# Score banks of the NSA selected and window branches: two heads of a pair share one PSUM bank for short key ranges

A Trainium2 kernel in Tile, reviewed for correctness before it was run.

## The reference

~~~python
import math
import jax, jax.numpy as jnp
from jax import lax
import numpy as np
D_MODEL = 1024
BATCH = 1
SEQ = 512
DEPTH = 2
RET_HEADS = 4
RET_DK = 128
RET_DV = 128
RET_CHUNK = 128
ROPE_BASE = 10000.0
NSA_HEADS = 8
NSA_KV_GROUPS = 2
NSA_HPG = NSA_HEADS // NSA_KV_GROUPS
NSA_HD = 64
CMP_BLOCK = 32
CMP_STRIDE = 16
SLC_BLOCK = 64
N_SELECT = 8
FORCED_LOCAL = 2
FORCE_BONUS = 1.0e4
WINDOW = 512
Q_BLOCK = 128
HGRN_HEADS = 8
HGRN_DK = D_MODEL // HGRN_HEADS
HGRN_DV = D_MODEL // HGRN_HEADS
HGRN_CHUNK = 64
D_FF = -(-8 * D_MODEL // (3 * 256)) * 256
EPS = 1e-6
EVEN_SIZES = ([RET_HEADS * RET_DK] * 2 + [RET_HEADS * RET_DV] * 2 + [NSA_HEADS * NSA_HD]
              + [NSA_KV_GROUPS * NSA_HD] * 6 + [3 * NSA_HEADS])
EVEN_IN = sum(EVEN_SIZES)
EVEN_MIX = RET_HEADS * RET_DV + NSA_HEADS * NSA_HD
ODD_SIZES = [HGRN_HEADS * HGRN_DK] * 2 + [HGRN_HEADS * HGRN_DV] * 2
ODD_IN = sum(ODD_SIZES)
ODD_MIX = HGRN_HEADS * HGRN_DV
N_EVEN = (DEPTH + 1) // 2
N_ODD = DEPTH // 2
kernel_name = "retnet_nsa_hgrn2_hybrid_trunk"
def _split(a, sizes):
    return jnp.split(a, list(np.cumsum(sizes)[:-1]), axis=-1)
def rmsnorm(x, g):
    xf = x.astype(jnp.float32)
    y = xf * lax.rsqrt(jnp.mean(xf * xf, axis=-1, keepdims=True) + EPS)
    return (y * g.astype(jnp.float32)).astype(x.dtype)
def rotary(x):
    S, d = x.shape[-2], x.shape[-1]
    half = d // 2
    inv = ROPE_BASE ** (-jnp.arange(half, dtype=jnp.float32) / half)
    ang = jnp.arange(S, dtype=jnp.float32)[:, None] * inv[None, :]
    cos, sin = jnp.cos(ang), jnp.sin(ang)
    x1, x2 = x[..., :half], x[..., half:]
    return jnp.concatenate([x1 * cos - x2 * sin, x1 * sin + x2 * cos], axis=-1)
def masked_softmax(s, mask):
    s = jnp.where(mask, s, -jnp.inf)
    m = jnp.max(s, axis=-1, keepdims=True)
    m = jnp.where(jnp.isfinite(m), m, 0.0)
    p = jnp.exp(s - m)
    return p / jnp.maximum(jnp.sum(p, axis=-1, keepdims=True), 1e-30)
def retention_chunkwise(q, k, v):
    B, H, S, dk = q.shape
    dv = v.shape[-1]
    C = min(RET_CHUNK, S)
    NC = S // C
    log_gamma = jnp.log(1.0 - 2.0 ** (-5.0 - jnp.arange(H, dtype=jnp.float32)))
    q = q.reshape(B, H, NC, C, dk)
    k = k.reshape(B, H, NC, C, dk)
    v = v.reshape(B, H, NC, C, dv)
    idx = jnp.arange(C, dtype=jnp.float32)
    diff = idx[:, None] - idx[None, :]
    causal = diff >= 0
    dmat = jnp.where(causal, jnp.exp(log_gamma[:, None, None] * jnp.where(causal, diff, 0.0)), 0.0)
    scores = jnp.einsum('bhncd,bhnsd->bhncs', q, k) * dmat[None, :, None]
    o_inner = jnp.einsum('bhncs,bhnse->bhnce', scores, v)
    k_dec = k * jnp.exp(log_gamma[:, None] * (C - 1 - idx)[None, :])[None, :, None, :, None]
    chunk_kv = jnp.einsum('bhncd,bhnce->nbhde', k_dec, v)
    gamma_c = jnp.exp(log_gamma * C)[None, :, None, None]
    def step(state, kv):
        return gamma_c * state + kv, state
    _, r_prev = lax.scan(step, jnp.zeros((B, H, dk, dv), jnp.float32), chunk_kv)
    q_dec = q * jnp.exp(log_gamma[:, None] * (idx + 1.0)[None, :])[None, :, None, :, None]
    o_cross = jnp.einsum('bhncd,nbhde->bhnce', q_dec, r_prev)
    return (o_inner + o_cross).reshape(B, H, S, dv)
def nsa_compress(kv, pos_emb, w1, w2):
    B, G, S, d = kv.shape
    r = CMP_BLOCK // CMP_STRIDE
    parts = kv.reshape(B, G, S // CMP_STRIDE, CMP_STRIDE, d)
    n = S // CMP_STRIDE - r + 1
    blocks = jnp.concatenate([parts[:, :, j:j + n] for j in range(r)], axis=3)
    flat = (blocks + pos_emb.astype(jnp.float32)).reshape(B, G, n, CMP_BLOCK * d)
    return jax.nn.gelu(flat @ w1.astype(jnp.float32)) @ w2.astype(jnp.float32)
def nsa_attention(q, k_cmp, v_cmp, k_slc, v_slc, k_win, v_win, gates):
    B, G, HPG, S, d = q.shape
    scale = d ** -0.5
    n_cmp = k_cmp.shape[2]
    n_slc = S // SLC_BLOCK
    n_sel = min(N_SELECT, n_slc)
    cs = np.arange(n_cmp) * CMP_STRIDE
    ce = cs + CMP_BLOCK - 1
    ss = np.arange(n_slc) * SLC_BLOCK
    se = ss + SLC_BLOCK - 1
    overlap = jnp.asarray(((cs[:, None] <= se[None, :]) & (ce[:, None] >= ss[None, :])).astype(np.float32))
    cmp_end = jnp.asarray(ce.astype(np.int32))
    ks_blocks = k_slc.reshape(B, G, n_slc, SLC_BLOCK, d)
    vs_blocks = v_slc.reshape(B, G, n_slc, SLC_BLOCK, d)
    kw_pad = jnp.pad(k_win, ((0, 0), (0, 0), (WINDOW, 0), (0, 0)))
    vw_pad = jnp.pad(v_win, ((0, 0), (0, 0), (WINDOW, 0), (0, 0)))
    bi = jnp.arange(B)[:, None, None, None]
    gi = jnp.arange(G)[None, :, None, None]
    jblk = jnp.arange(n_slc)
    offs = jnp.arange(SLC_BLOCK)
    def block(i):
        q0 = i * Q_BLOCK
        t = q0 + jnp.arange(Q_BLOCK)
        qb = lax.dynamic_slice_in_dim(q, q0, Q_BLOCK, axis=3)
        s_c = jnp.einsum('bghqd,bgnd->bghqn', qb, k_cmp) * scale
        p_c = masked_softmax(s_c, cmp_end[None, :] <= t[:, None])
        o_c = jnp.einsum('bghqn,bgnd->bghqd', p_c, v_cmp)
        imp = jnp.einsum('bgqn,nj->bgqj', jnp.sum(p_c, axis=2), overlap)
        bt = (t // SLC_BLOCK)[:, None]
        valid_s = jblk[None, :] <= bt
        forced = (jblk[None, :] == 0) | ((bt - jblk[None, :] >= 0) & (bt - jblk[None, :] < FORCED_LOCAL))
        score = jnp.where(valid_s, imp + jnp.where(forced, FORCE_BONUS, 0.0), -1e30)
        _, idx = lax.top_k(score, n_sel)
        kg = ks_blocks[bi, gi, idx].reshape(B, G, Q_BLOCK, n_sel * SLC_BLOCK, d)
        vg = vs_blocks[bi, gi, idx].reshape(B, G, Q_BLOCK, n_sel * SLC_BLOCK, d)
        kpos = (idx[..., None] * SLC_BLOCK + offs).reshape(B, G, Q_BLOCK, n_sel * SLC_BLOCK)
        s_s = jnp.einsum('bghqd,bgqkd->bghqk', qb, kg) * scale
        p_s = masked_softmax(s_s, (kpos <= t[None, None, :, None])[:, :, None])
        o_s = jnp.einsum('bghqk,bgqkd->bghqd', p_s, vg)
        kw = lax.dynamic_slice_in_dim(kw_pad, q0, WINDOW + Q_BLOCK, axis=2)
        vw = lax.dynamic_slice_in_dim(vw_pad, q0, WINDOW + Q_BLOCK, axis=2)
        spos = q0 - WINDOW + jnp.arange(WINDOW + Q_BLOCK)
        dist = t[:, None] - spos[None, :]
        valid_w = (dist >= 0) & (dist < WINDOW) & (spos[None, :] >= 0)
        s_w = jnp.einsum('bghqd,bgkd->bghqk', qb, kw) * scale
        o_w = jnp.einsum('bghqk,bgkd->bghqd', masked_softmax(s_w, valid_w), vw)
        gb = lax.dynamic_slice_in_dim(gates, q0, Q_BLOCK, axis=4)[..., None]
        return gb[0] * o_c + gb[1] * o_s + gb[2] * o_w
    out = lax.map(block, jnp.arange(S // Q_BLOCK))
    return jnp.transpose(out, (1, 2, 3, 0, 4, 5)).reshape(B, G * HPG, S, d)
def retention_nsa_mixer(h, w_in, w_out, pos_k, w1_k, w2_k, pos_v, w1_v, w2_v):
    B, S, _ = h.shape
    proj = (h @ w_in).astype(jnp.float32)
    (rq, rk, rv, rg, nq, kc, vc, ks, vs, kw, vw, ng) = _split(proj, EVEN_SIZES)
    heads = lambda a, n: jnp.transpose(a.reshape(B, S, n, -1), (0, 2, 1, 3))
    q_r = rotary(heads(rq, RET_HEADS))
    k_r = rotary(heads(rk, RET_HEADS)) * RET_DK ** -0.5
    o_r = retention_chunkwise(q_r, k_r, heads(rv, RET_HEADS))
    mu = jnp.mean(o_r, axis=-1, keepdims=True)
    var = jnp.mean(jnp.square(o_r - mu), axis=-1, keepdims=True)
    o_r = (o_r - mu) * lax.rsqrt(var + 1e-5)
    o_r = jnp.transpose(o_r, (0, 2, 1, 3)).reshape(B, S, RET_HEADS * RET_DV) * jax.nn.silu(rg)
    q_n = jnp.transpose(nq.reshape(B, S, NSA_KV_GROUPS, NSA_HPG, NSA_HD), (0, 2, 3, 1, 4))
    kvh = lambda a: jnp.transpose(a.reshape(B, S, NSA_KV_GROUPS, NSA_HD), (0, 2, 1, 3))
    k_cmp = nsa_compress(kvh(kc), pos_k, w1_k, w2_k)
    v_cmp = nsa_compress(kvh(vc), pos_v, w1_v, w2_v)
    gates = jnp.transpose(jax.nn.sigmoid(ng).reshape(B, S, 3, NSA_KV_GROUPS, NSA_HPG), (2, 0, 3, 4, 1))
    o_n = nsa_attention(q_n, k_cmp, v_cmp, kvh(ks), kvh(vs), kvh(kw), kvh(vw), gates)
    o_n = jnp.transpose(o_n, (0, 2, 1, 3)).reshape(B, S, NSA_HEADS * NSA_HD)
    mixed = jnp.concatenate([o_r, o_n], axis=-1).astype(h.dtype)
    return mixed @ w_out
def hgrn2_chunkwise(q, k, v, log_f):
    B, H, S, dk = q.shape
    dv = v.shape[-1]
    C = min(HGRN_CHUNK, S)
    NC = S // C
    to_chunks = lambda a: jnp.moveaxis(a.reshape(B, H, NC, C, a.shape[-1]), 2, 0)
    causal = jnp.tril(jnp.ones((C, C), dtype=bool))[:, :, None]
    def step(state, xs):
        qc, kc, vc, gc = xs
        b = jnp.cumsum(gc, axis=2)
        diff = b[:, :, :, None, :] - b[:, :, None, :, :]
        decay = jnp.exp(jnp.where(causal, diff, -jnp.inf))
        attn = jnp.sum(qc[:, :, :, None, :] * decay * kc[:, :, None, :, :], axis=-1)
        o = (jnp.einsum('bhnm,bhme->bhne', attn, vc)
             + jnp.einsum('bhnd,bhde->bhne', qc * jnp.exp(b), state))
        b_last = b[:, :, -1:, :]
        new_state = (jnp.exp(b_last[:, :, 0, :])[..., None] * state
                     + jnp.einsum('bhmd,bhme->bhde', kc * jnp.exp(b_last - b), vc))
        return new_state, o
    _, o = lax.scan(step, jnp.zeros((B, H, dk, dv), jnp.float32),
                    (to_chunks(q), to_chunks(k), to_chunks(v), to_chunks(log_f)))
    return jnp.moveaxis(o, 0, 2).reshape(B, H, S, dv)
def hgrn2_mixer(h, w_in, w_out, norm_g, lb):
    B, S, _ = h.shape
    proj = (h @ w_in).astype(jnp.float32)
    qp, fp, ip, gp = _split(proj, ODD_SIZES)
    heads = lambda a: jnp.transpose(a.reshape(B, S, HGRN_HEADS, -1), (0, 2, 1, 3))
    lb = jnp.maximum(lb, 0.0)
    log_f = jnp.logaddexp(jnp.log(lb), jnp.log1p(-lb) + jax.nn.log_sigmoid(fp))
    k = (1.0 - lb) * jax.nn.sigmoid(-fp)
    q = jax.nn.silu(qp) * HGRN_DK ** -0.5
    o = hgrn2_chunkwise(heads(q), heads(k), heads(ip), heads(log_f))
    o = o * lax.rsqrt(jnp.mean(o * o, axis=-1, keepdims=True) + EPS) * norm_g.astype(jnp.float32)
    o = jnp.transpose(o, (0, 2, 1, 3)).reshape(B, S, ODD_MIX) * jax.nn.sigmoid(gp)
    return o.astype(h.dtype) @ w_out
def swiglu(h, w1, w3, w2):
    return (jax.nn.silu(h @ w1) * (h @ w3)) @ w2
def setup_inputs(seed: int = 0) -> dict:
    key = jax.random.key(seed)
    ks = jax.random.split(key, 20)
    nrm = lambda k, shape, s: jax.random.normal(k, shape, jnp.float32) * s
    return {
        "x": nrm(ks[0], (BATCH, SEQ, D_MODEL), 1.0),
        "norm_mix_g": 1.0 + nrm(ks[1], (DEPTH, D_MODEL), 0.05),
        "norm_ffn_g": 1.0 + nrm(ks[2], (DEPTH, D_MODEL), 0.05),
        "final_norm_g": 1.0 + nrm(ks[3], (D_MODEL,), 0.05),
        "even_w_in": nrm(ks[4], (N_EVEN, D_MODEL, EVEN_IN), D_MODEL ** -0.5),
        "even_w_out": nrm(ks[5], (N_EVEN, EVEN_MIX, D_MODEL), EVEN_MIX ** -0.5),
        "cmp_pos_k": nrm(ks[6], (N_EVEN, CMP_BLOCK, NSA_HD), 0.1),
        "cmp_w1_k": nrm(ks[7], (N_EVEN, CMP_BLOCK * NSA_HD, NSA_HD), (CMP_BLOCK * NSA_HD) ** -0.5),
        "cmp_w2_k": nrm(ks[8], (N_EVEN, NSA_HD, NSA_HD), NSA_HD ** -0.5),
        "cmp_pos_v": nrm(ks[9], (N_EVEN, CMP_BLOCK, NSA_HD), 0.1),
        "cmp_w1_v": nrm(ks[10], (N_EVEN, CMP_BLOCK * NSA_HD, NSA_HD), (CMP_BLOCK * NSA_HD) ** -0.5),
        "cmp_w2_v": nrm(ks[11], (N_EVEN, NSA_HD, NSA_HD), NSA_HD ** -0.5),
        "odd_w_in": nrm(ks[12], (N_ODD, D_MODEL, ODD_IN), D_MODEL ** -0.5),
        "odd_w_out": nrm(ks[13], (N_ODD, ODD_MIX, D_MODEL), ODD_MIX ** -0.5),
        "hgrn_norm_g": 1.0 + nrm(ks[14], (N_ODD, HGRN_DV), 0.05),
        "hgrn_lb_logits": nrm(ks[15], (N_ODD, HGRN_HEADS * HGRN_DK), 1.0),
        "ffn_w1": nrm(ks[16], (DEPTH, D_MODEL, D_FF), D_MODEL ** -0.5),
        "ffn_w3": nrm(ks[17], (DEPTH, D_MODEL, D_FF), D_MODEL ** -0.5),
        "ffn_w2": nrm(ks[18], (DEPTH, D_FF, D_MODEL), D_FF ** -0.5),
    }
def reference(x, norm_mix_g, norm_ffn_g, final_norm_g, even_w_in, even_w_out,
              cmp_pos_k, cmp_w1_k, cmp_w2_k, cmp_pos_v, cmp_w1_v, cmp_w2_v,
              odd_w_in, odd_w_out, hgrn_norm_g, hgrn_lb_logits,
              ffn_w1, ffn_w3, ffn_w2):
    lb_sm = jax.nn.softmax(hgrn_lb_logits.astype(jnp.float32), axis=0)
    lb_all = jnp.cumsum(lb_sm, axis=0) - lb_sm[0:1]
    for layer in range(DEPTH):
        h = rmsnorm(x, norm_mix_g[layer])
        j = layer // 2
        if layer % 2 == 0:
            mix = retention_nsa_mixer(h, even_w_in[j], even_w_out[j],
                                      cmp_pos_k[j], cmp_w1_k[j], cmp_w2_k[j],
                                      cmp_pos_v[j], cmp_w1_v[j], cmp_w2_v[j])
        else:
            mix = hgrn2_mixer(h, odd_w_in[j], odd_w_out[j], hgrn_norm_g[j], lb_all[j])
        x = x + mix.astype(x.dtype)
        h = rmsnorm(x, norm_ffn_g[layer])
        x = x + swiglu(h, ffn_w1[layer], ffn_w3[layer], ffn_w2[layer]).astype(x.dtype)
    return rmsnorm(x, final_norm_g)
_drawn_inputs = setup_inputs
def setup_inputs(seed=0):
    import zlib
    import numpy as np
    out = dict(_drawn_inputs(seed))
    spreads = {}
    factors = {'cmp_pos_k': 21.451}
    for name, (base, spread) in spreads.items():
        noise = np.random.default_rng([zlib.crc32(name.encode()), seed]).standard_normal(out[name].shape)
        drawn = base * np.exp(spread * noise) if base else spread * noise
        out[name] = __import__('jax').numpy.asarray(drawn.astype(out[name].dtype))
    for name, factor in factors.items():
        out[name] = (out[name] * factor).astype(out[name].dtype)
    return out
~~~

## The kernel before

This version passed the check below.

Parts that the change does not touch are left out, as marked.

~~~python
import math
from contextlib import ExitStack
import numpy as np
import concourse.bass as bass
import concourse.tile as tile
from concourse import mybir
from concourse._compat import with_exitstack
from concourse.masks import make_identity
F32 = mybir.dt.float32
FR = mybir.dt.float32r
BF = mybir.dt.bfloat16
U8 = mybir.dt.uint8
AF = mybir.ActivationFunctionType
ALU = mybir.AluOpType
AX = mybir.AxisListType
PSUM = bass.MemoryType.PSUM
S = 512
D = 1024
KT = D // 128
DFF = 2816
NF = DFF // 128
EPS = 1e-6
NEG = -1e30
LEVELS = [1, 2, 4, 8, 16, 32, 64]
@with_exitstack
def trunk(ctx, tc, t_in, out):
    nc = tc.nc
    main = ctx.enter_context(tc.tile_pool(name="main", bufs=1))
    wp = ctx.enter_context(tc.tile_pool(name="wp", bufs=2))
    big = ctx.enter_context(tc.tile_pool(name="big", bufs=1))
    tmp = ctx.enter_context(tc.tile_pool(name="tmp", bufs=4))
    small = ctx.enter_context(tc.tile_pool(name="small", bufs=8))
    ps = ctx.enter_context(tc.tile_pool(name="ps", bufs=1, space=PSUM))
    mm = nc.tensor.matmul
    def bank(tag, name):
        bufs = {"mm": 2, "sc": 3, "tr": 2, "oo": 1}[tag]
        return ps.tile([128, 512], F32, name=name, tag=tag, bufs=bufs)
    def slab(i, name, dt=F32):
        return big.tile([128, 4, 512], dt, name=name, tag=f"B{i}")
    def cell(i, name, dt=F32):
        return big.tile([128, 512], dt, name=name, tag=f"c{i}")
    def temp(name, dt=F32):
        return tmp.tile([128, 512], dt, name=name, tag="t")
# ... lines 44 to 53 left out
    xall = main.tile([128, KT, S], F32, name="xall")
    xT = [xall[:, k, :] for k in range(KT)]
    hh = [wp.tile([128, S], FR, name=f"hh{k}", tag=f"hh{k}", bufs=1) for k in range(KT)]
    hl = [wp.tile([128, S], FR, name=f"hl{k}", tag=f"hl{k}", bufs=1) for k in range(KT)]
    gains = main.tile([128, 5, KT], F32, name="gains")
    wfirst = [cell(20 + k, f"wfirst{k}") for k in range(KT)]
    nc.sync.dma_start(out=gains, in_=t_in["gains"])
    for k in range(KT):
        (nc.sync if k else nc.scalar).dma_start(out=xT[k], in_=t_in["xT"][k * 128:(k + 1) * 128, :])
        nc.sync.dma_start(out=wfirst[k], in_=t_in["w_first"][k])
    ones = main.tile([128, 128], F32, name="ones")
    nc.vector.memset(ones, 1.0)
    idle = bank("oo", "idle")
    for j in range(9):
        mm(idle[:, 0:128], ones, ones, start=True, stop=True)
    ident = main.tile([128, 128], F32, name="ident")
    make_identity(nc, ident)
    identb = main.tile([128, 128], BF, name="identb")
    nc.vector.tensor_copy(identb, ident)
    cmask = main.tile([128, 128], F32, name="cmask")
    nc.gpsimd.memset(cmask, 0.0)
    nc.gpsimd.affine_select(out=cmask, in_=cmask, pattern=[[-1, 128]], compare_op=ALU.is_ge,
                            fill=NEG, base=0, channel_multiplier=1)
    cmaskb = main.tile([128, 128], BF, name="cmaskb")
    nc.vector.tensor_copy(cmaskb, cmask)
    onesr = main.tile([128, 128], FR, name="onesr")
    nc.scalar.copy(onesr, ones)
    mhalf = main.tile([128, 8], F32, name="mhalf")
    nc.vector.memset(mhalf, -0.5)
    lo_eng = [nc.vector]
    def load_split(src, n, name, raw=None):
        if raw is None:
            raw = wp.tile([128, 1024], F32, name=f"raw_{name}", tag="raw", bufs=2)
# ... lines 87 to 89 left out
        for c in range(0, n, 512):
            m = min(512, n - c)
            part = raw[c // 512][:, :m]
            hi = wp.tile([128, 512], FR, name=f"whi_{name}_{c}", tag="whi", bufs=5)
            nc.scalar.copy(hi[:, :m], part)
            lo = wp.tile([128, 512], FR, name=f"wlo_{name}_{c}", tag="wlo", bufs=5)
            lo_eng[c // 512 % len(lo_eng)].tensor_tensor(out=lo[:, :m], in0=part, in1=hi[:, :m].bitcast(F32),
                                                         op=ALU.subtract)
            halves.append((hi, lo))
        return halves
    def accumulate(o, ws, width, xs, first, last, j0=0):
        n = len(xs)
        for j, (xh, xl) in enumerate(xs):
            hi, lo = ws[(j0 + j) * width // 512]
            c = (j0 + j) * width % 512
            wh, wl = hi[:, c:c + width], lo[:, c:c + width]
            mm(o, wh, xh, start=first and j == 0, stop=False)
            mm(o, wh, xl, start=False, stop=False)
            mm(o, wl, xh, start=False, stop=last and j == n - 1)
    def project(src, name, width=128, tag="mm"):
        o = bank(tag, f"p_{name}")
        ws = load_split(src, KT * width, name)
        accumulate(o[:width, :], ws, width, list(zip(hh, hl)), True, True)
        return o
    def project_steps(src, name, then):
# ... lines 115 to 123 left out
    def split(dst_h, dst_l, src, eng=None):
        nc.scalar.copy(dst_h, src)
        (eng or nc.vector).tensor_tensor(out=dst_l, in0=src, in1=dst_h.bitcast(F32), op=ALU.subtract)
    class Norm:
        def __init__(self, which, operands=True):
            self.which, self.operands, self.R = which, operands, None
            self.acc = main.tile([128, S], F32, name=f"acc{which}", tag="acc", bufs=1)
# ... lines 131 to 134 left out
        def operand(self, k):
            g = gains[:, self.which, k:k + 1]
            nc.scalar.activation(out=hh[k], in_=xT[k], func=AF.Copy, scale=g)
            nc.vector.scalar_tensor_tensor(out=hl[k], in0=xT[k], scalar=g, in1=hh[k].bitcast(F32),
                                           op0=ALU.mult, op1=ALU.subtract)
        def square(self, k, cs=slice(0, S), eng=None):
            w = self.which
            if k == 0:
                nc.scalar.activation(out=self.acc, in_=xT[k], func=AF.Square)
                return
            if k < KT - 1:
                sq = temp(f"sq{w}_{k}")
                nc.scalar.activation(out=sq, in_=xT[k], func=AF.Square)
                (eng or nc.gpsimd).tensor_tensor(out=self.acc, in0=self.acc, in1=sq, op=ALU.add)
                return
            if cs.start == 0:
                self.last = temp(f"sq{w}_{k}")
            nc.scalar.activation(out=self.last[:, cs], in_=xT[k][:, cs], func=AF.Square)
            if self.operands:
                nc.vector.tensor_tensor(out=self.acc[:, cs], in0=self.acc[:, cs], in1=self.last[:, cs], op=ALU.add)
        def scale(self, k, cs):
            g = gains[:, self.which, k:k + 1]
            if k == KT - 1:
                nc.vector.tensor_scalar(out=xT[k][:, cs], in0=xT[k][:, cs], scalar1=g, scalar2=None, op0=ALU.mult)
            else:
                nc.scalar.activation(out=xT[k][:, cs], in_=xT[k][:, cs], func=AF.Copy, scale=g)
        def sums(self, c0=0, c1=4):
            w = self.which
            p = bank("tr", f"ss{w}_{c0}")
            for c in range(c0, c1):
                cb = slice(c * 128, (c + 1) * 128)
                mm(p[:, c:c + 1], self.acc[:, cb], ones[:, 0:1], start=True, stop=self.operands)
                if not self.operands:
                    mm(p[:, c:c + 1], self.last[:, cb], ones[:, 0:1], start=False, stop=True)
            ms = small.tile([128, 4], F32, name=f"ms{w}_{c0}", tag="ms", bufs=4)
            nc.vector.tensor_scalar(out=ms[:, c0:c1], in0=p[:, c0:c1], scalar1=1.0 / D, scalar2=EPS,
                                    op0=ALU.mult, op1=ALU.add)
            r = small.tile([128, 4], F32, name=f"r{w}_{c0}", tag="r", bufs=4)
            nc.gpsimd.tensor_tensor(out=r[:, c0:c1], in0=ms[:, c0:c1], in1=mhalf[:, c0:c1], op=ALU.pow)
            return r
        def spread(self, r):
            w = self.which
            p = bank("tr", f"rb{w}")
            for c in range(4):
                mm_last = mm(p[:, c * 128:(c + 1) * 128], r[:, c:c + 1].to_broadcast([128, 128]), ident,
                             start=True, stop=True)
            self.R = main.tile([128, S], F32, name=f"R{w}", tag="R", bufs=1)
            nc.scalar.copy(self.R, p)
# ... lines 183 to 186 left out
    def residual_out(wsrc, k0, k1, xs, norm, name, tail=None):
        for m in range(KT):
            o = bank("sc" if m % 2 else "mm", f"{name}{m}")
            ws = []
            for c0 in range(k0, k1, 8):
                n = min(8, k1 - c0)
                ws.append((c0, n, load_split(wsrc[m, :, c0 * 128:(c0 + n) * 128], n * 128, f"{name}{m}_{c0}")))
            parts = [slice(0, S)] if tail is None or m < KT - 1 else [slice(0, 256), slice(256, 512)]
            for cs in parts:
                for c0, n, w in ws:
                    accumulate(o[:, cs], w, 128, [(a[:, cs], b[:, cs]) for a, b in xs[c0:c0 + n]],
                               c0 == k0, c0 + n == k1)
                nc.vector.tensor_tensor(out=xT[m][:, cs], in0=o[:, cs], in1=xT[m][:, cs], op=ALU.add)
                if norm is not None:
                    norm.take(m, cs)
                    if tail is not None:
                        norm.scale(m, cs)
                if len(parts) > 1:
                    tail(cs)
    def ffn(layer, norm, norm_next, tail=None):
# ... lines 207 to 212 left out
        for f0, f1 in ((0, NF // 2), (NF // 2, NF)):
            for f in range(f0, f1):
                a = project(w13[layer, 2 * f], f"a{layer}_{f}")
                R = norm.R if norm.R is not None else norm.factor()
                b = project(w13[layer, 2 * f + 1], f"b{layer}_{f}", tag="sc")
                ta = temp(f"ta{layer}_{f}")
                nc.vector.tensor_tensor(out=ta, in0=a, in1=R, op=ALU.mult)
                nc.scalar.activation(out=ta, in_=ta, func=AF.Silu)
                g = temp(f"g{layer}_{f}")
                nc.vector.tensor_tensor(out=g, in0=b, in1=ta, op=ALU.mult)
                nc.gpsimd.tensor_tensor(out=g, in0=g, in1=R, op=ALU.mult)
                split(*gs[f], g)
            end = f1 == NF
            residual_out(w2[layer], f0, f1, gs, norm_next if end else None, f"y{layer}_{f0}_", tail if end else None)
    n0 = Norm(0)
    w0 = t_in["w_in0"]
    qa0 = slab(0, "qa0", FR)
    QA = [[qa0[:, t, :] for t in range(4)], [cell(t, f"qa1_{t}", FR) for t in range(4)]]
    KA, VV = slab(2, "ka", FR), slab(3, "vv", FR)
    KB = slab(4, "kb", FR)
    cosR, sinR, dmat, qdec = (cell(j, n) for j, n in ((6, "cosR"), (7, "sinR"), (10, "dmat"), (11, "qdec")))
    kc2 = [cell(24 + j, f"kc2_{j}") for j in range(4)]
    cw1 = [cell(20 + j, f"cw1_{j}").rearrange("p (j e) -> p j e", j=8) for j in range(4)]
    first = [bank("mm", "p_c0"), bank("mm", "p_c1"), bank("sc", "p_k0"), bank("sc", "p_k1")]
    for k in range(KT):
        n0.operand(k)
# ... lines 239 to 241 left out
    for k in range(KT):
        n0.square(k, eng=nc.vector)
    pv = [project(w0[4], "v0", tag="sc")]
    r0 = n0.sums()
    pv.append(bank("oo", "p_v1"))
    ws = load_split(w0[5], D, "v1")
    for k in range(KT):
        if k == KT // 2:
            spread = n0.spread(r0)
        with tc.issue_after(spread) if k >= KT // 2 else ExitStack():
            accumulate(pv[1], ws, 128, [(hh[k], hl[k])], k == 0, k == KT - 1, k)
    R0 = n0.R
    for j in range(4):
        nc.sync.dma_start(out=cw1[j].rearrange("p j e -> p (j e)"), in_=t_in["cmp_w1"][:, j * 512:(j + 1) * 512])
    cw2 = main.tile([64, 192], F32, name="cw2")
    nc.sync.dma_start(out=cw2, in_=t_in["cmp_w2"])
    cpos = main.tile([128, 2, 16], F32, name="cpos")
    nc.sync.dma_start(out=cpos, in_=t_in["cmp_pos"])
    cmpmask = main.tile([128, 4, 32], F32, name="cmpmask")
# ... lines 261 to 277 left out
    def parts(name, src):
        hi, lo = (tmp.tile([128, 512], FR, name=f"{name}{x}", tag="PT", bufs=4) for x in "hl")
        split(hi, lo, src)
        return hi, lo
    for br in range(2):
        kf = temp(f"kf{br}")
        nc.vector.tensor_tensor(out=kf, in0=first[2 + br], in1=R0, op=ALU.mult)
        for part, dst in zip(parts(f"kf{br}", kf), (KA, KB)):
            for g in range(2):
                for h in range(2):
                    nc.sync.dma_start(out=dst[h * 64:h * 64 + 64, 2 * br + g, :].bitcast(F32),
                                      in_=part[g * 64:g * 64 + 64].bitcast(F32))
    VVr = VV.rearrange("p (b g) (c h d) -> p b g c h d", b=2, h=2, d=64)
    for br in range(2):
        p = pv[br]
        vf = temp(f"vf{br}")
        nc.vector.tensor_tensor(out=vf, in0=p, in1=R0, op=ALU.mult)
        pt = bank("tr", f"vt_{br}")
        for c in range(4):
            nc.tensor.transpose(pt[:, c * 128:(c + 1) * 128], vf[:, c * 128:(c + 1) * 128], ident)
        src = pt.rearrange("p (c g d) -> p g c d", c=4, g=2)
        nc.scalar.copy(VVr[:, br, :, :, 0, :], src)
        nc.vector.tensor_tensor(out=VVr[:, br, :, :, 1, :], in0=src, in1=VVr[:, br, :, :, 0, :].bitcast(F32),
                                op=ALU.subtract)
    kca = main.tile([128, 2, 32], FR, name="kca")
    kcb = main.tile([128, 2, 32], FR, name="kcb")
    vc = main.tile([96, 2, 128], FR, name="vc")
    for z in (kca.rearrange("p g n -> p (g n)"), kcb.rearrange("p g n -> p (g n)"),
              vc.rearrange("p g d -> p (g d)")):
        nc.scalar.activation(out=z, in_=ones[:z.shape[0], 0:1].to_broadcast(list(z.shape)), func=AF.Copy, scale=0.0)
    for s in range(2):
        ph = bank("sc", f"h1_{s}")
        for half in range(2):
            x = cell(12 + 2 * s + half, f"xkv{s}{half}")[:, 0:496].rearrange("p (j g i) -> p j g i", j=8, g=2)
# ... lines 312 to 317 left out
            for j in range(8):
                mm(ph[:64, 0:62], cw1[2 * s + half][:, j, :], x[:, j].rearrange("p g i -> p (g i)"),
                   start=half == 0 and j == 0, stop=half == 1 and j == 7)
        xs_ = small.tile([64, 62], F32, name=f"gx{s}", tag="gx", bufs=2)
        nc.scalar.copy(xs_, ph[:64, 0:62])
        u = small.tile([64, 62], F32, name=f"gu{s}", tag="gu", bufs=2)
        nc.vector.tensor_tensor(out=u, in0=xs_, in1=xs_, op=ALU.mult)
        nc.vector.tensor_scalar(out=u, in0=u, scalar1=0.044715, scalar2=1.0, op0=ALU.mult, op1=ALU.add)
        nc.vector.tensor_tensor(out=u, in0=u, in1=xs_, op=ALU.mult)
        nc.scalar.activation(out=u, in_=u, func=AF.Tanh, scale=math.sqrt(2.0 / math.pi))
        nc.vector.tensor_scalar(out=u, in0=u, scalar1=0.5, scalar2=0.5, op0=ALU.mult, op1=ALU.add)
        nc.vector.tensor_tensor(out=u, in0=u, in1=xs_, op=ALU.mult)
        po = bank("sc", f"h2_{s}")
        if s == 0:
            mm(po[:, 0:62], cw2[:, 0:128], u, start=True, stop=True)
            for g in range(2):
                src = po[:, g * 31:g * 31 + 31]
                nc.scalar.copy(kca[:, g, 0:31], src)
                nc.vector.tensor_tensor(out=kcb[:, g, 0:31], in0=src, in1=kca[:, g, 0:31].bitcast(F32),
                                        op=ALU.subtract)
        else:
            for g in range(2):
                mm(po[:31, g * 64:g * 64 + 64], u[:, g * 31:g * 31 + 31], cw2[:, 128:192], start=True, stop=True)
            src = po[:31, 0:128].rearrange("p (g d) -> p g d", g=2)
            for r in (0, 32):
# ... lines 343 to 345 left out
    graw = wp.tile([128, 1024], F32, name="raw_ng", tag="raw", bufs=2)[:, 0:256]
    nc.sync.dma_start(out=graw, in_=t_in["w_ng"])
    gw = wp.tile([128, 512], FR, name="gw", tag="whi", bufs=5).rearrange("p (k two n) -> p k two n", two=2, n=32)
# ... lines 349 to 352 left out
    for k in range(KT):
        mm(p[:64, :], gw[:, k].rearrange("p two n -> p (two n)"), hh[k], start=k == 0, stop=k == KT - 1)
        if k < KT - 1:
            mm(p[:32, :], gw[:, k, 0, :], hl[k], start=False, stop=False)
        if k == KT - 2:
            mm(p[:32, :], gw[:, k + 1, 0, :], hl[k + 1], start=False, stop=False)
    tg = temp("tg")
    nc.scalar.copy(tg[:32, :], p[32:64, :])
    nc.vector.tensor_tensor(out=tg[:32, :], in0=p[:32, :], in1=tg[:32, :], op=ALU.add)
    nc.vector.tensor_tensor(out=tg[:32, :], in0=tg[:32, :], in1=R0[:32, :], op=ALU.mult)
    gates = main.tile([128, 4, 32], F32, name="gates")
    pt = bank("tr", "ngt")
    for c in range(4):
        nc.tensor.transpose(pt[:, c * 32:(c + 1) * 32], tg[:32, c * 128:(c + 1) * 128], ident[:32, :32])
    nc.scalar.activation(out=gates.rearrange("p a b -> p (a b)"), in_=pt[:, 0:128], func=AF.Sigmoid)
    for t in range(4):
        p = project(w0[6 + t], f"nq{t}")
        qf = temp(f"qf{t}")
        nc.vector.scalar_tensor_tensor(out=qf, in0=p, scalar=0.125, in1=R0, op0=ALU.mult, op1=ALU.mult)
        for i, part in enumerate(parts(f"qf{t}", qf)):
            for g in range(2):
                h = g ^ i
                nc.sync.dma_start(out=QA[g][t][h * 64:h * 64 + 64].bitcast(F32),
                                  in_=part[g * 64:g * 64 + 64].bitcast(F32))
    Y = slab(1, "y0")
    AHEAD = 2
    turn = [-1]
    def nsa(i):
        n = (i + 1) * 128
        qs = slice(i * 128, n)
        pc = tmp.tile([128, 8, 32], F32, name=f"pc{i}", tag="pc", bufs=1)
        nc.gpsimd.memset(pc[:, :, 31:32], 0.0)
        for g in range(2):
            sc = bank("sc", f"sc{i}_{g}")
            for t in range(4):
                o = sc[:, t * 32:t * 32 + 32]
                mm(o, QA[g][t][:, qs], kca[:, g, :], start=True, stop=False)
                mm(o, QA[g][t][:, qs], kcb[:, g, :], start=False, stop=True)
            nc.vector.tensor_tensor(out=pc[:, g * 4:g * 4 + 4, 0:31],
                                    in0=sc[:, 0:128].rearrange("p (h n) -> p h n", h=4)[:, :, 0:31],
                                    in1=cmpmask[:, i:i + 1, 0:31].to_broadcast([128, 4, 31]), op=ALU.add)
        mx = small.tile([128, 8], F32, name=f"mx{i}", tag="mx", bufs=2)
        nc.vector.tensor_reduce(out=mx, in_=pc[:, :, 0:31], axis=AX.X, op=ALU.max)
        nc.vector.tensor_scalar(out=mx, in0=mx, scalar1=0.5 * NEG, scalar2=None, op0=ALU.max)
        nc.vector.tensor_tensor(out=pc[:, :, 0:31], in0=pc[:, :, 0:31],
                                in1=mx.unsqueeze(2).to_broadcast([128, 8, 31]), op=ALU.subtract)
        nc.scalar.activation(out=pc[:, :, 0:31], in_=pc[:, :, 0:31], func=AF.Exp)
        sm = small.tile([128, 8], F32, name=f"smc{i}", tag="mx", bufs=2)
        nc.vector.tensor_reduce(out=sm, in_=pc[:, :, 0:31], axis=AX.X, op=ALU.add)
        nc.vector.tensor_scalar(out=sm, in0=sm, scalar1=1e-30, scalar2=None, op0=ALU.max)
        nc.vector.reciprocal(sm, sm)
        nc.vector.tensor_tensor(out=sm, in0=sm, in1=gates[:, i, 0:8], op=ALU.mult)
        nc.vector.tensor_tensor(out=pc[:, :, 0:31], in0=pc[:, :, 0:31],
                                in1=sm.unsqueeze(2).to_broadcast([128, 8, 31]), op=ALU.mult)
        return pc
    def nsa_cmp(i, pc):
        pct = []
        for g in range(2):
            ptr = bank("tr", f"pct{i}_{g}")
            for t in range(4):
                nc.tensor.transpose(ptr[:32, t * 128:(t + 1) * 128], pc[:, g * 4 + t, :], ident)
            pt = tmp.tile([96, 512], FR, name=f"pct{i}_{g}", tag="pct", bufs=2)
            nc.scalar.copy(pt[0:32], ptr[0:32])
            nc.scalar.copy(pt[64:96], ptr[0:32])
            nc.vector.tensor_tensor(out=pt[32:64], in0=ptr[0:32], in1=pt[0:32].bitcast(F32), op=ALU.subtract)
            pct.append(pt)
        return pct
    def nsa_scores(i, g, tp, br):
        n = (i + 1) * 128
        qs = slice(i * 128, n)
        st = small.tile([128, 8], F32, name=f"st{i}_{g}{tp}_{br}", tag="st", bufs=4)
        Ps = []
        for x in range(2):
            t = 2 * tp + x
            u = f"{i}_{g}{t}_{br}"
            s_ = bank("sc", f"s{u}")
            mm(s_[:, 0:n], QA[g][t][:, qs], KA[:, 2 * br + g, 0:n], start=True, stop=False)
            mm(s_[:, 0:n], QA[g][t][:, qs], KB[:, 2 * br + g, 0:n], start=False, stop=False)
            mm(s_[:, qs], identb, cmaskb, start=False, stop=True)
            nc.vector.tensor_reduce(out=st[:, x:x + 1], in_=s_[:, 0:n], axis=AX.X, op=ALU.max, negate=True)
            r = turn[0] = (turn[0] + 1) % 6
            P = cell((23, 27)[r % 2], f"P{u}") if r >= 4 else tmp.tile([128, 512], F32, name=f"P{u}", tag="P", bufs=4)
            nc.scalar.activation(out=P[:, 0:n], in_=s_[:, 0:n], func=AF.Exp, bias=st[:, x:x + 1],
                                 accum_out=st[:, 2 + x:3 + x])
            Ps.append(P)
        nc.vector.reciprocal(st[:, 4:6], st[:, 2:4])
        c0 = (1 + br) * 8 + g * 4 + 2 * tp
        nc.vector.tensor_tensor(out=st[:, 6:8], in0=st[:, 4:6], in1=gates[:, i, c0:c0 + 2], op=ALU.mult)
        for x in range(2):
            nc.gpsimd.tensor_tensor(out=Ps[x][:, 0:n], in0=Ps[x][:, 0:n],
                                    in1=st[:, 6 + x:7 + x].to_broadcast([128, n]), op=ALU.mult)
        return Ps
    def nsa_values(i, g, tp, br, Ps, o):
        for j0 in range(0, i + 1, 2):
            js = range(j0, min(j0 + 2, i + 1))
            w = len(js) * 256
            ptr = bank("tr", f"pt{i}_{g}{tp}_{br}_{j0}")
            for a, (j, x) in enumerate((j, x) for j in js for x in range(2)):
                nc.tensor.transpose(ptr[:, a * 128:(a + 1) * 128], Ps[x][:, j * 128:(j + 1) * 128], ident)
            ph, pl = (tmp.tile([128, 512], FR, name=f"P{part}{i}_{g}{tp}_{br}_{j0}", tag="PT", bufs=4)
                      for part in "hl")
            split(ph[:, 0:w], pl[:, 0:w], ptr[:, 0:w])
            for a, j in enumerate(js):
                v = VV[:, 2 * br + g, j * 128:(j + 1) * 128]
                cs, oc = slice(a * 256, a * 256 + 256), slice(tp * 256, tp * 256 + 256)
                mm(o[0:64, oc], v[:, 0:64], pl[:, cs], start=False, stop=False)
                mm(o[:, oc], v, ph[:, cs], start=False, stop=tp == 1 and br == 1 and j == i)
    def nsa_close(i, g, o):
        z = temp(f"z{i}_{g}")
        nc.scalar.copy(z[0:64, :], o[64:128, :])
        nc.vector.tensor_tensor(out=Y[g * 64:g * 64 + 64, :, i * 128:(i + 1) * 128],
                                in0=chunks(o[0:64, :]), in1=chunks(z[0:64, :]), op=ALU.add)
    def nsa_steps():
        units = [(i, g, tp, br) for i in range(4) for g in range(2) for tp in range(2) for br in range(2)]
        pc, Ps, cur = {}, {}, {}
        def scores(u):
            Ps[u] = nsa_scores(*u)
        def step(k):
            i, g, tp, br = u = units[k]
            if k == 0:
                pc[0] = nsa(0)
            if g + tp + br == 0:
                pc[i] = nsa_cmp(i, pc[i])
            for ahead in range(k + AHEAD if k else 0, k + AHEAD + 1):
                if ahead < len(units):
                    scores(units[ahead])
            if tp + br == 0:
                cur["o"] = bank("oo", f"oT{i}_{g}")
                mm(cur["o"], vc[:, g, :], pc[i][g], start=True, stop=False)
            nsa_values(*u, Ps.pop(u), cur["o"])
            if tp + br == 2:
                nsa_close(i, g, cur["o"])
            if k % 8 == 3 and i < 3:
                pc[i + 1] = nsa(i + 1)
        return [(units[k][0] + 1, lambda k=k: step(k)) for k in range(len(units))]
# ... lines 488 to 491 left out
    kdec = main.tile([128, 4], F32, name="kdec")
# ... lines 493 to 497 left out
    for h in range(4):
        gt = cell(rcells[h][3], f"rg{h}")
        p = project(w0[10 + 4 * h + 3], f"rg{h}")
        nc.vector.tensor_tensor(out=gt, in0=p, in1=R0, op=ALU.mult)
        nc.scalar.activation(out=gt, in_=gt, func=AF.Silu)
        rt[h] = [gt]
    def retnet_in(h):
# ... lines 505 to 517 left out
    def retnet_mix(h):
# ... lines 519 to 521 left out
        def scores():
            qr, kr, v, gt = rt[h]
            s_ = bank("mm", f"rs{h}")
            for c in range(4):
                mm(s_[:, blk[c]], kr[:, blk[c]], qr[:, blk[c]], start=True, stop=True)
            d["at"] = at = temp(f"at{h}")
            nc.vector.tensor_tensor(out=chunks(at), in0=chunks(s_),
                                    in1=dmat[:, hc].unsqueeze(1).to_broadcast([128, 4, 128]), op=ALU.mult)
            pk = bank("mm", f"rkt{h}")
            for c in range(3):
                nc.tensor.transpose(pk[:, blk[c]], kr[:, blk[c]], ident)
            nc.scalar.activation(out=kr[:, 0:384], in_=pk[:, 0:384], func=AF.Copy, scale=kdec[:, h:h + 1])
            nc.gpsimd.tensor_tensor(out=chunks(qr)[:, 1:4], in0=chunks(qr)[:, 1:4],
                                    in1=qdec[:, hc].unsqueeze(1).to_broadcast([128, 3, 128]), op=ALU.mult)
        def outer():
# ... lines 537 to 539 left out
            gc = (1.0 - 2.0 ** (-5.0 - h)) ** 128
            st = None
            pv = bank("mm", f"rkv{h}")
            for c in range(3):
                mm(pv[:, blk[c]], kr[:, blk[c]], v[:, blk[c]], start=True, stop=True)
            for c in range(4):
                mm(o[:, blk[c]], at[:, blk[c]], v[:, blk[c]], start=True, stop=st is None)
                if st is not None:
                    mm(o[:, blk[c]], qr[:, blk[c]], st, start=False, stop=True)
                if c < 3:
                    new = small.tile([128, 128], F32, name=f"rst{h}_{c}", tag="state", bufs=4)
                    if st is None:
                        nc.scalar.copy(new, pv[:, blk[c]])
                    else:
                        nc.vector.scalar_tensor_tensor(out=new, in0=st, scalar=gc, in1=pv[:, blk[c]],
                                                       op0=ALU.mult, op1=ALU.add)
                    st = new
        def norm():
            o = d["o"]
            mv = small.tile([128, 4, 2], F32, name=f"mv{h}", tag="mv", bufs=2)
            for i in range(4):
                bs = small.tile([128, 6], F32, name=f"bs{h}_{i}", tag="bs", bufs=4)
                nc.vector.bn_stats(bs, o[:, blk[i]])
                nc.vector.bn_aggr(mv[:, i, :], bs)
            rs = small.tile([128, 4], F32, name=f"rs{h}", tag="rs", bufs=2)
# ... lines 565 to 585 left out
    for h in range(4):
        ret = ret + (weave((0, 1, mixes[h]), (0, 1, ins[h + 1])) if h < 3 else mixes[h])
    for _, step in weave((0, 1, nsa_steps()), (0, 0.8, ret)):
        step()
# ... lines 590 to 599 left out
    lmask = tmp.tile([128, 8, 256], U8, name="lmask", tag="pct", bufs=2)
# ... lines 601 to 603 left out
    hg = main.tile([128, 1], F32, name="hg")
    nc.sync.dma_start(out=hg, in_=t_in["hgrn_g"])
    lg = main.tile([128, 8], F32, name="lg")
    nc.sync.dma_start(out=lg, in_=t_in["lb_logits"])
    lb = main.tile([128, 8], F32, name="lb")
    lb1 = main.tile([128, 8], F32, name="lb1")
    nc.vector.tensor_tensor(out=lb, in0=lg, in1=lg, op=ALU.subtract)
    nc.scalar.activation(out=lb, in_=lb, func=AF.Exp)
    nc.vector.reciprocal(lb1, lb)
    nc.vector.tensor_tensor(out=lb, in0=lb, in1=lb1, op=ALU.mult)
    nc.vector.tensor_tensor(out=lb, in0=lb, in1=lb, op=ALU.subtract)
    nc.vector.tensor_scalar(out=lb, in0=lb, scalar1=0.0, scalar2=None, op0=ALU.max)
    nc.vector.tensor_scalar(out=lb1, in0=lb, scalar1=-1.0, scalar2=1.0, op0=ALU.mult, op1=ALU.add)
    MH = [slab(0, "m1h_a", FR), slab(1, "m1h_b", FR)]
    ML = [slab(2, "m1l_a", FR), slab(3, "m1l_b", FR)]
    hs = {}
    def hgrn_in(h):
        q, k, f, v, gt, A, T = hs[h] = [cell(4 * j + h % 4, f"h{n}{h}") for j, n in enumerate("qkfvgAT")]
        def forget(p=None):
            p = p or project(w1[4 * h + 1], f"hf{h}")
            nc.vector.tensor_tensor(out=f, in0=p, in1=n2.R, op=ALU.mult)
            nc.scalar.activation(out=k, in_=f, func=AF.Sigmoid, scale=-1.0)
            nc.scalar.activation(out=f, in_=f, func=AF.Sigmoid)
            nc.vector.tensor_scalar(out=f, in0=f, scalar1=lb1[:, h:h + 1], scalar2=lb[:, h:h + 1],
                                    op0=ALU.mult, op1=ALU.add)
            nc.gpsimd.tensor_tensor(out=k, in0=k, in1=lb1[:, h:h + 1].to_broadcast([128, 512]), op=ALU.mult)
        def query(p=None):
            p = p or project(w1[4 * h], f"hq{h}")
            nc.vector.tensor_tensor(out=q, in0=p, in1=n2.R, op=ALU.mult)
            nc.scalar.activation(out=A, in_=q, func=AF.Sigmoid)
            nc.gpsimd.tensor_tensor(out=q, in0=q, in1=A, op=ALU.mult)
        def value(p=None):
            tok_major(chunks(v), p or project(w1[4 * h + 2], f"hi{h}"), f"hi{h}", n2.R, T)
        def gate():
            p = project(w1[4 * h + 3], f"hg{h}")
            nc.vector.tensor_tensor(out=gt, in0=p, in1=n2.R, op=ALU.mult)
            nc.scalar.activation(out=gt, in_=gt, func=AF.Sigmoid)
        return [forget, query, value, gate]
    def hgrn_mix(h):
# ... lines 643 to 647 left out
        def summed(prod, n, name):
            ph = tmp.tile([128, 512], FR, name=f"{name}h{h}", tag="PT", bufs=4)
            pl = tmp.tile([128, 512], FR, name=f"{name}l{h}", tag="PT", bufs=4)
            split(ph[:, 0:n], pl[:, 0:n], prod[:, 0:n])
            o = bank("sc", f"{name}{h}")
            mm(o[:, 0:n], onesr, ph[:, 0:n], start=True, stop=False)
            mm(o[:, 0:n], onesr, pl[:, 0:n], start=False, stop=True)
            return o
        def begin():
# ... lines 657 to 659 left out
            d["pr1"] = pr1 = tmp.tile([128, 512], F32, name=f"qk1{h}", tag="P", bufs=4)
# ... lines 661 to 665 left out
        def level(li):
            B = LEVELS[li]
# ... lines 668 to 670 left out
            M = 128 - B
            Ao = A.rearrange("p (a two b) -> p a two b", two=2, b=B)[:M, :, 1, :]
            if B == 1:
                s_ = summed(d["pr1"], 256, "lv0")
            elif B == 2:
                pr = tmp.tile([128, 512], F32, name=f"qk2{h}", tag="P", bufs=4)
                pr4 = pr.rearrange("p (e a b) -> p e a b", e=2, b=2)
                for e in range(2):
                    nc.gpsimd.tensor_tensor(out=pr4[:, e], in0=q4[:, :, 1, :],
                                            in1=k4[:, :, 0, e:e + 1].to_broadcast([128, npair, 2]), op=ALU.mult)
                s_ = summed(pr, 512, "lv1")
                nc.vector.copy_predicated(out=Ao, mask=lmask[:M, 7, :].rearrange("p (a b) -> p a b", b=B),
                                          data=s_[:M, 256:512].rearrange("p (a b) -> p a b", b=B))
            else:
                s_ = bank("sc", f"lv{h}_{li}")
                for c in range(4):
                    mm(s_[:M, c * 64:(c + 1) * 64].rearrange("p (a b) -> p a b", b=B),
                       k[:, c * 128:c * 128 + M], q4[:, c * nb:(c + 1) * nb, 1, :], start=True, stop=True)
            new = s_[:M, 0:256].rearrange("p (a b) -> p a b", b=B)
            if B == 64:
                nc.scalar.copy(Ao, new)
            else:
                nc.vector.copy_predicated(out=Ao, mask=lmask[:M, li, :].rearrange("p (a b) -> p a b", b=B), data=new)
            t2 = d["T"].rearrange("p (a two) -> p a two", two=2)
# ... lines 695 to 702 left out
        def outer():
# ... lines 704 to 710 left out
            for c in range(3):
                mm(pk[:, blk[c]], ktok[:, blk[c]], v[:, blk[c]], start=True, stop=True)
            d["o"] = o = bank("oo", f"ho{h}")
            st = None
            for c in range(4):
                mm(o[:, blk[c]], A[:, blk[c]], v[:, blk[c]], start=True, stop=st is None)
                if st is not None:
                    mm(o[:, blk[c]], q[:, blk[c]], st, start=False, stop=True)
                if c < 3:
                    new = small.tile([128, 128], F32, name=f"st{h}_{c}", tag="state", bufs=4)
                    if st is None:
                        nc.scalar.copy(new, pk[:, blk[c]])
                    else:
                        nc.vector.scalar_tensor_tensor(out=new, in0=st, scalar=Tc[:, c:c + 1], in1=pk[:, blk[c]],
                                                       op0=ALU.mult, op1=ALU.add)
                    st = new
        def norm():
            o = d["o"]
            sq = q
            nc.scalar.activation(out=sq, in_=o, func=AF.Square)
            ms = small.tile([128, 4], F32, name=f"hms{h}", tag="ms", bufs=4)
            nc.vector.tensor_reduce(out=ms, in_=chunks(sq), axis=AX.X, op=ALU.add)
            nc.vector.tensor_scalar(out=ms, in0=ms, scalar1=1.0 / 128, scalar2=EPS * 128, op0=ALU.mult, op1=ALU.add)
            rs = small.tile([128, 4], F32, name=f"hrs{h}", tag="rs", bufs=2)
# ... lines 735 to 749 left out
    n2.factor()
    first += [project(w1[0], "hq0"), project(w1[2], "hi0", tag="sc")]
    for p, step in zip(first, parts[0]):
        step(p)
    order = [(0, 2)]
    for h in range(1, 8):
        order += [(h, 0), (h, 1), (h, 2)] + ([(h - 3, 3)] if 3 <= h < 7 else [])
    order += [(h, 3) for h in (6, 7, 4, 5)]
    at_beat = {e: n for n, e in enumerate(order)}
    steps = [(n, 0, parts[h][p]) for (h, p), n in at_beat.items() if n]
    for h in range(8):
        *mix, close = hgrn_mix(h)
        start, pace = at_beat[h, 2] + 0.7, 0.65 if h < 7 else 0.4
        steps += [(start + pace * j, 1 + h, step) for j, step in enumerate(mix)]
        steps.append((max(at_beat[h, 3], start + pace * len(mix)) + 0.1, 1 + h, close))
    for *_, step in sorted(steps, key=lambda e: e[:2]):
        step()
    mixed = [(MH[k // 4][:, k % 4, :], ML[k // 4][:, k % 4, :]) for k in range(8)]
    n3 = Norm(3)
    residual_out(t_in["w_out"][1], 0, KT, mixed, n3, "mo1_")
    n4 = Norm(4, operands=False)
    def finish(cs):
        c0, c1 = cs.start // 128, cs.stop // 128
        y = slab(c0 // 2, f"yout{c0}").rearrange("p (c e) n -> p c (e n)", e=2)
        banks = {(c, e): bank("oo" if e and c % 2 == 0 else "sc" if e else "mm", f"yt{c}_{e}")
                 for c in range(c0, c1) for e in range(2)}
        def turn_over(ks):
# ... lines 777 to 783 left out
        for c in range(c0, c1):
            for e in range(2):
                o = y[:, c - c0, e * 512:(e + 1) * 512]
                if e or c0 == 0:
                    nc.scalar.activation(out=o, in_=banks[c, e], func=AF.Copy, scale=r[:, c:c + 1])
                else:
                    nc.vector.tensor_scalar(out=o, in0=banks[c, e], scalar1=r[:, c:c + 1], scalar2=None, op0=ALU.mult)
            nc.sync.dma_start(out=out[c * 128:(c + 1) * 128, :], in_=y[:, c - c0, :])
# ... lines 792 to 797 left out
def _layout(i):
# ... lines 799 to 846 left out
    qd = np.stack([np.tile(np.exp(l * (idx + 1))[None, :], (128, 1)) for l in lgam], 1)
# ... lines 848 to 854 left out
    a["lmask"] = np.ascontiguousarray(np.tile(lm, (1, 1, 4))).astype(f32)
    return a
def kernel(**inputs):
# ... lines 858 to 861 left out
    aps = {n: nc.dram_tensor(n, a.shape, mybir.dt.from_np(a.dtype), kind="ExternalInput").ap()
           for n, a in arrays.items()}
    out = nc.dram_tensor("out", (S, D), F32, kind="ExternalOutput").ap()
# ... lines 865 to 869 left out
~~~

## The change

For the first two query blocks the key range `n` is at most 256 columns, so the scores of both heads in a pair fit in the two halves of one 2 KiB PSUM bank. The change places head `x` at column `256 * x`, takes both row maxima with one three-dimensional `tensor_reduce`, and then runs the two exponentials. This removes one vector instruction per unit and one `sc` bank per pair. Longer ranges keep one bank and one reduction per head.

~~~diff
--- before.py
+++ after.py
@@ -420,22 +420,33 @@
     def nsa_scores(i, g, tp, br):
         n = (i + 1) * 128
         qs = slice(i * 128, n)
         st = small.tile([128, 8], F32, name=f"st{i}_{g}{tp}_{br}", tag="st", bufs=4)
-        Ps = []
+        Ps, both = [], n <= 256
         for x in range(2):
             t = 2 * tp + x
             u = f"{i}_{g}{t}_{br}"
-            s_ = bank("sc", f"s{u}")
-            mm(s_[:, 0:n], QA[g][t][:, qs], KA[:, 2 * br + g, 0:n], start=True, stop=False)
-            mm(s_[:, 0:n], QA[g][t][:, qs], KB[:, 2 * br + g, 0:n], start=False, stop=False)
-            mm(s_[:, qs], identb, cmaskb, start=False, stop=True)
-            nc.vector.tensor_reduce(out=st[:, x:x + 1], in_=s_[:, 0:n], axis=AX.X, op=ALU.max, negate=True)
+            if x == 0 or not both:
+                s_ = bank("sc", f"s{u}")
+            c = 256 * x if both else 0
+            o = s_[:, c:c + n]
+            mm(o, QA[g][t][:, qs], KA[:, 2 * br + g, 0:n], start=True, stop=False)
+            mm(o, QA[g][t][:, qs], KB[:, 2 * br + g, 0:n], start=False, stop=False)
+            mm(o[:, i * 128:n], identb, cmaskb, start=False, stop=True)
             r = turn[0] = (turn[0] + 1) % 6
             P = cell((23, 27)[r % 2], f"P{u}") if r >= 4 else tmp.tile([128, 512], F32, name=f"P{u}", tag="P", bufs=4)
-            nc.scalar.activation(out=P[:, 0:n], in_=s_[:, 0:n], func=AF.Exp, bias=st[:, x:x + 1],
-                                 accum_out=st[:, 2 + x:3 + x])
-            Ps.append(P)
+            Ps.append((P, o))
+            if both and x == 0:
+                continue
+            if both:
+                nc.vector.tensor_reduce(out=st[:, 0:2], in_=s_.rearrange("p (x n) -> p x n", x=2)[:, :, 0:n],
+                                        axis=AX.X, op=ALU.max, negate=True)
+            else:
+                nc.vector.tensor_reduce(out=st[:, x:x + 1], in_=o, axis=AX.X, op=ALU.max, negate=True)
+            for y in range(2) if both else (x,):
+                nc.scalar.activation(out=Ps[y][0][:, 0:n], in_=Ps[y][1], func=AF.Exp, bias=st[:, y:y + 1],
+                                     accum_out=st[:, 2 + y:3 + y])
+        Ps = [P for P, _ in Ps]
         nc.vector.reciprocal(st[:, 4:6], st[:, 2:4])
         c0 = (1 + br) * 8 + g * 4 + 2 * tp
         nc.vector.tensor_tensor(out=st[:, 6:8], in0=st[:, 4:6], in1=gates[:, i, c0:c0 + 2], op=ALU.mult)
         for x in range(2):
~~~

## The check

The check is the build for the chip, then a run in the instruction-level simulator with its race detector on. The run must end, and the outputs must be finite and agree with the reference within bounds. The ways it can end:

A. it passes
B. a data race: two accesses to the same memory (SBUF, PSUM or DRAM) that nothing orders, a PSUM bank conflict among them
C. a semaphore race: a wait that different increments can meet, or an increment or clear that is not ordered with a wait and can change what the wait sees
D. deadlock or hang: instructions wait on each other for ever, whether the build finds the cycle, the simulator stops, or the run times out
E. NaN or inf turns up in an output or on the way
F. wrong values: finite, but they differ from the reference by more than the check allows
G. a read of memory that was never written or still holds another tile's data, or an access out of bounds
H. the build refuses the kernel: no space, an operand or instruction that the hardware rules do not allow, or a check of the builder such as low-precision accumulation
I. the chip stops the program with an error

## The review, before the run

**Accumulation groups in one bank (the place that deserves least trust).** With `both` true, head 0 issues three matmuls into columns 0..n. Head 1 then issues three into 256..256+n of the same bank, the first with `start=True`.
- The Trainium skill's PSUM page says such a start clears the written-bits of the whole bank over the written quadrants, but not the data. It would damage head 0 only if head 0's group were still open.
- In code order it is closed: `mm(o[:, i * 128:n], identb, cmaskb, start=False, stop=True)` ends head 0 before `x == 1` begins.
- A scheduler swap could break this. However, both groups write one tile in one bank, and Tile keeps same-bank accesses within a tensor in order.
- The earlier, passing code relies on the same order. `nsa` puts four two-matmul groups into one `sc` bank. `Norm.sums` with `operands=False` opens column `c+1` after a two-step group on column `c`.

**Columns.**
- `o = s_[:, c:c + n]`, so the mask lands at `c + i*128 .. c + n`.
- For i=0, head 1 uses 256..384 with the mask over all of it. For i=1 it uses 256..512 with the mask on 384..512. Neither leaves the bank.
- For i=2 and 3, n is 384 or 512, `both` is false, `c` is 0, and the slice equals the old `qs`.

**Reduction.**
- `s_.rearrange("p (x n) -> p x n", x=2)[:, :, 0:n]` is [128, 2, n] with output `st[:, 0:2]`.
- For i=0 it reads 0..128 and 256..384, all written. The gaps 128..256 and 384..512 are never read.
- For i=1 the view is fully contiguous, so collapsing dimensions would be a concern. `tensor_reduce(out=ms, in_=chunks(sq), ...)` already reduces a contiguous [128, 4, 128] view into [128, 4].
- `negate=True` was already used, and each head still gets its own maximum.

**Ordering across engines.**
- The reduction reads both halves, so it waits for all six matmuls.
- Each exponential takes `bias=st[:, y:y + 1]`, so ScalarE starts on this bank after VectorE has finished with it. No pair of engines is on the bank at once.
- The next tenant of the bank waits for both exponentials through the tile release.
- `accum_out` writes columns 2 and 3, and the reciprocal reads `st[:, 2:4]` afterwards.

**Python control flow.**
- `Ps, both = [], n <= 256` unpacks as a list and a bool.
- `s_` made at `x == 0` survives to `x == 1`. After `continue`, the trip at `x == 1` handles both heads.
- `for y in range(2) if both else (x,)` parses as one conditional expression. In the unpaired case `Ps[x]` already exists.
- `Ps = [P for P, _ in Ps]` restores the list of tiles that the later multiply and `nsa_values` expect.

**Slots of P.**
- `turn` still advances once per head, so units take r = 0,1 / 2,3 / 4,5: four `P` slots plus cells 23 and 27.
- Step 0 issues units 0 to 2. Step 1 issues unit 3 after `nsa_values` of unit 0 has consumed r = 0,1. At most six are live, as before.
- Both tiles of a pair are now requested before either is written. A slot is taken at first write, and the exponentials write them in the same order as before.

**Bank pressure and deadlock.** `sc` has three buffers. A paired unit now takes one bank where it took two. Head 1's matmuls need only `QA`, `KA`, `KB`, `identb` and `cmaskb`, none of which waits on this bank, so no cycle appears. What remains is a changed schedule interacting with the woven retention steps, some of which are not shown. Demand there only falls.

**Numerics.** Operands, dtypes, matmul widths, mask and bias are unchanged. Results should be the same as before.

Chances: A 94%, B 1%, C 0.5%, D 1.5%, E 0.5%, F 1%, G 0.5%, H 0.9%, I 0.1%.

Forecast: A

## The result

The version passed the check. It also gave the right result on a Trainium2 chip.

## Which parts matter

Each of these was run through the same check:

- the change without its part at lines 428 to 437 (from `s_ = bank("sc", f"s{u}")`) of the kernel before: passed the check

## Why

The riskiest place is the shared bank. For i = 0 and i = 1, `n` is 128 or 256, so `both` is true. One `sc` tile then receives two accumulation groups of three matmuls, head 0 at columns 0..n and head 1 at 256..256+n.

Head 1 opens with `start=True`. By the Trainium skill's PSUM page, such a start clears the written-bits of the whole bank over the written quadrants and leaves the data alone. Head 0 is safe because its last add, `mm(o[:, i * 128:n], identb, cmaskb, start=False, stop=True)`, precedes head 1's first matmul. Both groups write one tile in one bank, and Tile keeps those accesses in code order.

A natural slip would be to interleave the heads: both `KA` matmuls, then both `KB` matmuls, then both masks. Head 1's start would clear head 0's bits, and head 0's `KB` product would overwrite its `KA` product. On a chip, by that page, the values would be wrong with no error raised. This variant was not run.

The mask's address changed with the layout. The old `s_[:, qs]` became `o[:, i * 128:n]`, which moves with `c`. For head 1 that is 256..384 at i = 0 and 384..512 at i = 1. Had `qs` stayed, head 1's mask would have landed in head 0's columns. Head 1's start had just cleared the bits there, so the mask would have replaced scores, and head 1 would have had no causal mask. This was not run either.

The joint reduction reads `[:, :, 0:n]` of a two-part view. At i = 0 columns 128..256 and 384..512 of the bank are not written for this tile, and the slice skips them. Without `0:n` the reduction would have taken in columns that this tile never wrote.

The reduction needs all six matmuls, and each exponential needs the reduction's `st[:, y:y + 1]` as bias. TensorE, VectorE and ScalarE therefore take the bank one after another. `accum_out` writes columns 2 and 3 of `st` before the reciprocal reads them.

The `P` slots keep their old rotation. `turn` advances once per head, and the exponentials first write the tiles in the same head order as before. Step 0 scores units 0, 1 and 2, which take all six places. Unit 3 returns to r = 0 and 1 after `nsa_values` of unit 0 in code order. Demand for `sc` banks falls from two to one for a paired unit, and no operand of head 1's matmuls depends on head 0's result.

For i = 2 and i = 3, `n` is 384 or 512. `c` is 0, each head has its own bank, and the old sequence of instructions remains.

The run with the part at lines 428 to 437 left out passed too. It goes back to the former score loop with an unused `both`, provided that the final `Ps = [P for P, _ in Ps]` belongs to that part, since the old loop appends bare tiles. It therefore says nothing more about the paired path. The evidence does not settle whether the pairing saves time: head 0's exponential now waits for head 1's matmuls, and no timing is shown.

## On a chip

The version also gave the right result on a Trainium2 chip, so the pass is not left to the simulator alone. The Trainium skill's PSUM page says that two engines on one bank and quadrant at once raise an error and that clearing the written-bits of a group that is still accumulating gives wrong sums silently; the correct result speaks against both in that run. Speed remains open, because nothing shown measures it.

## The review in hindsight

The forecast of A was right. The deciding step was to ask whether head 0's group could still be open when head 1's `start=True` cleared the bank. The review closed it with the `stop=True` mask matmul in code order, and then with two older places that put several groups into one bank: `nsa` and `Norm.sums`. It also checked the second danger of a packed bank, the gaps at i = 0, by writing out the column ranges that the reduction reads.

One support is thinner than it reads. For the contiguous view at i = 1 the review cites `tensor_reduce(out=ms, in_=chunks(sq), ...)` as already reducing a [128, 4, 128] view. The body of `chunks` is among the lines left out, and `sq` is the SBUF cell `q`, not a PSUM tile. The shape follows from the [128, 4] output, and the run agrees, so the conclusion stands.

## What to carry to other kernels

When two accumulation groups are packed into one PSUM bank, list every matmul with its start flag in order, and check that the earlier group's last add comes before the later group's start, because a start clears the written-bits of the whole bank over the quadrants it writes. Recompute each slice that used to be relative to the whole tile, masks included, with the new column offset. Check that a joint read over the packed halves skips the columns no matmul wrote. A closed group's data survives a later start in the same bank where the later group's matmuls do not write. Check as well that no other engine reads or writes the bank while the later group's matmuls run.
